# A change to a kernel

A Trainium2 kernel in raw Bass. Each change is traced through the code before it is run; then its result is given, and at the end why.

## The inputs

From the reference program:

~~~python
D_MODEL = 2048
BATCH = 1
SEQ = 256
DEPTH = 2
CHUNK = 64
Q_BLOCK = 128
SB_HEADS = 6
SB_HEAD_DIM = 128
SB_WIDTH = SB_HEADS * SB_HEAD_DIM
SSM_WIDTH = D_MODEL // 4
SSM_GROUP = 16
SSM_GROUPS = SSM_WIDTH // SSM_GROUP
SSM_STATE = 64
DSA_HEADS = 6
DSA_HEAD_DIM = 128
DSA_WIDTH = DSA_HEADS * DSA_HEAD_DIM
IDX_HEADS = 16
IDX_DIM = 64
DSA_MAX_TOPK = 256
REL_BUCKETS = 32
REL_MAX_DIST = 128
D_MIX = SB_WIDTH + SSM_WIDTH + DSA_WIDTH
D_FF = 5504
CONV_WIDTH = 3
N_MOD = 6
LN_EPS = 1e-5
DEEPNORM_ALPHA = (2 * DEPTH) ** 0.25
DEEPNORM_BETA = (8 * DEPTH) ** -0.25
IN_SIZES = (SB_WIDTH, SB_WIDTH, SB_WIDTH, SSM_WIDTH, DSA_WIDTH, DSA_WIDTH, DSA_WIDTH,
            IDX_HEADS * IDX_DIM, IDX_DIM, IDX_HEADS)
IN_COLS = sum(IN_SIZES)
IN_SPLIT_POINTS = tuple(int(s) for s in np.cumsum(IN_SIZES)[:-1])
kernel_name = "hybrid_sb_s5_dsa_deepnorm_adaln_trunk"
_drawn_inputs = setup_inputs
def setup_inputs(seed: int = 0) -> dict:
    key = jax.random.key(seed)
    ks = jax.random.split(key, 25)
    f32 = jnp.float32
    L, G, P, Hc = DEPTH, SSM_GROUPS, SSM_STATE, SSM_GROUP
    def nrm(k, shape, s):
        return jax.random.normal(k, shape, f32) * s
    n_idx = jnp.arange(P, dtype=f32)
    return {
        "x": nrm(ks[0], (BATCH, SEQ, D_MODEL), 1.0),
        "c": nrm(ks[1], (BATCH, D_MODEL), 1.0),
        "w_ada": nrm(ks[2], (L, D_MODEL, N_MOD * D_MODEL), 0.5 * D_MODEL ** -0.5),
        "b_ada": nrm(ks[3], (L, N_MOD * D_MODEL), 0.01),
        "w_in": nrm(ks[4], (L, D_MODEL, IN_COLS), D_MODEL ** -0.5),
        "w_out": nrm(ks[5], (L, D_MIX, D_MODEL), DEEPNORM_BETA * D_MIX ** -0.5),
        "ssm_a_re": -0.5 + nrm(ks[6], (L, G, P), 0.01),
        "ssm_a_im": math.pi * n_idx + nrm(ks[7], (L, G, P), 0.01),
        "ssm_log_dt": jax.random.uniform(ks[8], (L, G), f32, math.log(1e-3), math.log(1e-1)),
        "ssm_b_re": nrm(ks[9], (L, G, P, Hc), (2 * Hc) ** -0.5),
        "ssm_b_im": nrm(ks[10], (L, G, P, Hc), (2 * Hc) ** -0.5),
        "ssm_c_re": nrm(ks[11], (L, G, Hc, P), 0.5 ** 0.5),
        "ssm_c_im": nrm(ks[12], (L, G, Hc, P), 0.5 ** 0.5),
        "ssm_d": nrm(ks[13], (L, G, Hc), 1.0),
        "w_glu": nrm(ks[14], (L, SSM_WIDTH, SSM_WIDTH), SSM_WIDTH ** -0.5),
        "b_glu": nrm(ks[15], (L, SSM_WIDTH), 0.01),
        "rel_bias": nrm(ks[16], (REL_BUCKETS, DSA_HEADS), 0.2),
        "ln1_g": 1.0 + nrm(ks[17], (L, D_MODEL), 0.02),
        "ln1_b": nrm(ks[18], (L, D_MODEL), 0.02),
        "w_up": nrm(ks[19], (L, D_MODEL, 2 * D_FF), D_MODEL ** -0.5),
        "conv_w": nrm(ks[20], (L, CONV_WIDTH, 2 * D_FF), CONV_WIDTH ** -0.5),
        "conv_b": nrm(ks[21], (L, 2 * D_FF), 0.01),
        "w_down": nrm(ks[22], (L, D_FF, D_MODEL), DEEPNORM_BETA * D_FF ** -0.5),
        "ln2_g": 1.0 + nrm(ks[23], (L, D_MODEL), 0.02),
        "ln2_b": nrm(ks[24], (L, D_MODEL), 0.02),
    }
def setup_inputs(seed=0):
    import zlib
    import numpy as np
    out = dict(_drawn_inputs(seed))
    spreads = {}
    factors = {'b_ada': 4.092,
     'ssm_a_re': 200.0,
     'b_glu': 64.0,
     'rel_bias': 4.14,
     'conv_b': 8.0,
     'ssm_a_im': 18.599,
     'ssm_log_dt': 18.862,
     'ssm_b_re': 29.649,
     'ssm_b_im': 29.496,
     'ssm_c_re': 28.2,
     'ssm_c_im': 29.598}
    for name, (base, spread) in spreads.items():
        noise = np.random.default_rng([zlib.crc32(name.encode()), seed]).standard_normal(out[name].shape)
        drawn = base * np.exp(spread * noise) if base else spread * noise
        out[name] = jnp.asarray(drawn.astype(out[name].dtype))
    for name, factor in factors.items():
        out[name] = (out[name] * factor).astype(out[name].dtype)
    return out
~~~

## The kernel

This version passes the check below. Parts that the changes do not touch are left out, as marked.

~~~python
import math
from contextlib import ExitStack
import numpy as np
import concourse.bass as bass
from concourse import mybir
F32 = mybir.dt.float32
F32R = mybir.dt.float32r
I32 = mybir.dt.int32
ALU = mybir.AluOpType
ACT = mybir.ActivationFunctionType
AX = mybir.AxisListType
ds = bass.ds
P = 128
T = 256
D = 2048
DT = D // P
DEPTH = 2
# ... lines 18 to 24 left out
CH = DT * P
ALPHA = (2 * DEPTH) ** 0.25
SCALE = P ** -0.5
# ... lines 28 to 38 left out
PHASES = [("in", IN_UNITS), ("out", DT // 2), ("upA", FA), ("dnA", DT), ("upB", FB), ("dnB", DT)]
# ... lines 40 to 51 left out
BASE = bases()
def ada_counts(l, name):
    n = dict(PHASES)[name]
    if name == "in":
        if l == 0:
            return [2] * 3 + [1] * 10 + [2] * 11 + [0]
        return [2] * 3 + [0] * 10 + [2] * 6 + [1] * 4 + [0, 0]
    if name == "out":
        return [2] * 3 + [1] * (n - 4) + [0]
# ... lines 61 to 67 stand in the diff
    for l in range(DEPTH):
        for name, _ in PHASES:
            first[l, name] = at
            at += sum(ada_counts(l, name))
    return first, at
ADA_FIRST, ADA_ALL = ada_order()
assert ADA_ALL == (DEPTH * 6 - 2) * DT, ADA_ALL
# ... lines 75 to 91 left out
def chunk_sizes(name, j):
    if name == "in":
        return (CH, DT * 16) if j == TAIL0 else (CH, CH)
    if name == "dnA":
        return 11 * P, 11 * P
    if name == "dnB":
        return 11 * P, 10 * P
    return CH, CH
def trunk(nc, xT, pack, w_ada, w_in, w_tail, w_out, w_up, w_dnA, w_dnB, ssm_w, w_glu, rel, onehot, out):
# ... lines 101 to 103 left out
    with top:
        def sb(st, name, cols, dt=F32):
            return st.enter_context(nc.sbuf_tensor(name, [P, cols], dt))
        def sem(name):
            return top.enter_context(nc.semaphore(name))
        raw = [sb(top, f"raw{i}", 2 * CH) for i in range(2)]
        hi = [sb(top, f"hi{i}", CH, F32R) for i in range(2)]
        lo = [sb(top, f"lo{i}", CH, F32R) for i in range(2)]
        ada_w = [sb(top, f"ada_w{i}", D) for i in range(2)]
        ada_acc = sb(top, "ada_acc", D)
        uh = sb(top, "uh", DT * T, F32R)
        ul = sb(top, "ul", DT * T, F32R)
# ... lines 116 to 194 left out
        fsum = sb(st, "fsum", T)
        fsq = sb(st, "fsq", T)
        shift = sb(st, "shift", T)
        var = sb(st, "var", T)
        xsq = sb(st, "xsq", 4 * T)
# ... lines 200 to 204 left out
        ps = [top.enter_context(nc.psum_tensor(f"bank{i}", [P, 512], F32)) for i in range(8)]
# ... lines 206 to 216 left out
        x_landed, pack_landed, rel_landed, out_stored = sem("x_landed"), sem("pack_landed"), sem("rel_landed"), sem("out_stored")
        raw_landed = [sem(f"raw_landed{i}") for i in range(2)]
        ada_landed = [sem(f"ada_landed{i}") for i in range(2)]
        start_landed = [sem(f"start_landed{i}") for i in range(START_RING)]
        start_used = sem("start_used")
        raw_used = sem("raw_used")
        ada_used = sem("ada_used")
        hi_ready, lo_ready = sem("hi_ready"), sem("lo_ready")
        hi_passed, chunk_done = sem("hi_passed"), sem("chunk_done")
        in_taken = sem("in_taken")
        out_taken = sem("out_taken")
        acc_clear, acc_ready, acc_summed, mod_taken = sem("acc_clear"), sem("acc_ready"), sem("acc_summed"), sem("mod_taken")
        cond_sig, cond_ready, const_ready = sem("cond_sig"), sem("cond_ready"), sem("const_ready")
        relb_ready, bias_rows, bias_copied, bias_stored = sem("relb_ready"), sem("bias_rows"), sem("bias_copied"), sem("bias_stored")
        s5_par, tables_ready = sem("s5_par"), sem("tables_ready")
        ssm_landed, cproj_ready = sem("ssm_landed"), sem("cproj_ready")
        rot_ready, rot_used = sem("rot_ready"), sem("rot_used")
        bu_done, bu_taken, h_ready, y_read, y_taken = (
            sem("bu_done"), sem("bu_taken"), sem("h_ready"), sem("y_read"), sem("y_taken"))
        gelu_sq, gelu_arg, gelu_sig, gelu_done = sem("gelu_sq"), sem("gelu_arg"), sem("gelu_sig"), sem("gelu_done")
        glu_landed, z_done, z_sig, glu_done = sem("glu_landed"), sem("z_done"), sem("z_sig"), sem("glu_done")
        iw_turned, iw_ready = sem("iw_turned"), sem("iw_ready")
        idx_done, idx_relu, idx_used = sem("idx_done"), sem("idx_relu"), sem("idx_used")
        sel_ready, bias_landed, bm_ready = sem("sel_ready"), sem("bias_landed"), sem("bm_ready")
# ... lines 241 to 247 stand in the diff
        uf_ready, uh_ready = sem("uf_ready"), sem("uh_ready")
        ul_ready, ul3_ready = sem("ul_ready"), sem("ul3_ready")
        x_ready, xv_ready, res_stored, res_landed = (
            sem("x_ready"), sem("xv_ready"), sem("res_stored"), sem("res_landed"))
        y_ready, conv_done, sig_ready, hf_ready, hh_ready, hl_ready = (
            sem("y_ready"), sem("conv_done"), sem("sig_ready"), sem("hf_ready"), sem("hh_ready"), sem("hl_ready"))
        block = top.enter_context(nc.Block())
        def slots(eng, l, name, slot):
# ... lines 256 to 261 left out
            j = {"upA": 1, "upB": 1, "out": 3, "dnA": 2, "dnB": 5}.get(name, 0)
# ... lines 263 to 279 left out
        def units_before(l, name):
            return sum(n for ll in range(l + 1) for nm, n in PHASES if nm != "in" and BASE[ll, nm] < BASE[l, name])
# ... lines 282 to 301 left out
        def unit_source(l, name, j, jj):
# ... lines 303 to 306 left out
            src = {"out": w_out, "upA": w_up, "upB": w_up, "dnA": w_dnA, "dnB": w_dnB}[name]
# ... lines 308 to 313 left out
        def _(sp_):
            sp_.dma_start(pk[:], pack).then_inc(pack_landed, 16)
            for n in range(START):
                if n >= START_RING:
                    sp_.wait_ge(start_used, n - START_RING + 1)
                m, kt = n // DT, n % DT
                sp_.dma_start(start_slot(n), w_ada[0, kt * P:(kt + 1) * P, m * D:(m + 1) * D]).then_inc(
# ... lines 321 to 323 left out
            def load_unit(l, name, j, jj):
                m = BASE[l, name] + j
                mm = BASE[l, name] + jj
# ... lines 327 to 331 left out
                sp_.dma_start(raw[mm % 2][:, 0:n], unit_source(l, name, j, jj)).then_inc(raw_landed[mm % 2], 16)
            def load_ada(a, p, first_a):
# ... lines 334 to 337 left out
                if isinstance(a, int):
                    m, kt = a // DT + 2, a % DT
                    src = w_ada[m // 6, kt * P:(kt + 1) * P, (m % 6) * D:(m % 6 + 1) * D]
# ... lines 341 to 346 left out
            for l in range(DEPTH):
                for name, n in PHASES:
                    def slot(j, jj):
# ... lines 350 to 355 left out
                        if name == "in":
                            if jj == 0:
                                if l:
                                    sp_.wait_ge(chunk_done, 2 * BASE[l, "in"])
# ... lines 360 to 380 left out
        def _(pe):
            mm = nc.tensor.matmul
# ... lines 383 to 387 left out
            def sum_acc(n):
                pe.wait_ge(acc_ready, n + 1)
                take_bank(7, mod_taken, n + 1)
                for t in range(DT):
                    last = mm(ps[7][:, t:t + 1], ada_acc[:, t * P:(t + 1) * P], ones[:, 0:1], start=True, stop=True)
                last.then_inc(acc_summed, 1)
            def unit(l, name, j, jj, wait_groups=(), between=()):
                m = BASE[l, name] + j
                p = (BASE[l, name] + jj) % 2
# ... lines 397 to 399 left out
                else:
                    pe.wait_ge(out_taken, j + (units_before(l, name) + 1))
                down = name in ("dnA", "dnB")
                for c in range(2):
                    tokens = name == "in" and DV0 <= jj < HEAD0
                    bank = ps[2 * p] if down or c == 0 else ps[2 * p + 1]
# ... lines 406 to 408 left out
                    ah, al = (hh, hl) if down else (uh, ul)
# ... lines 410 to 412 left out
                    pe.wait_ge(hi_ready, m * 2 + (c + 1))
                    for part, wt in (("hi", hi[c]), ("lo", lo[c])):
                        if part == "lo":
                            pe.wait_ge(lo_ready, m * 2 + (c + 1))
                        for k, kt in enumerate(order):
                            if part == "hi":
# ... lines 419 to 421 left out
                            for act in ((ah, al) if part == "hi" else (ah,)):
                                begin = part == "hi" and k == 0 and act is ah and not ((down or tokens) and c == 1)
                                end = part == "lo" and k == kts - 1 and not ((down or tokens) and c == 0)
                                a = act[:, (kt0 + kt) * T:(kt0 + kt + 1) * T]
                                w = wt[:, kt * cols:(kt + 1) * cols]
                                if tokens:
                                    for t in range(2):
                                        last = mm(ps[2 * p + t][:, 0:T], a[:, t * P:(t + 1) * P], w, start=begin,
                                                  stop=end, skip_group_check=True)
                                else:
                                    last = mm(bank[0:cols, 0:T], w, a, start=begin, stop=end, skip_group_check=True)
                        last.then_inc(hi_passed if part == "hi" else chunk_done, 1)
# ... lines 434 to 436 left out
            def s5_in(l, k):
# ... lines 438 to 444 left out
                for i in range(2):
                    b = (2 * k + i) % 4
                    for part in range(2):
                        last = mm(ps[4 + i][:, part * T:(part + 1) * T],
                                  ssm[32 * b:32 * b + 32, part * 512 + a * P:part * 512 + (a + 1) * P],
                                  ssmu[32 * b:32 * b + 32, a * T:(a + 1) * T], start=True, stop=True)
                last.then_inc(bu_done, 1)
            def s5_out(l, k):
# ... lines 453 to 458 left out
                for i in range(2):
                    s = 2 * k + i
                    b = s % 4
                    for part in range(2):
                        last = mm(ps[7][32 * b:32 * b + 32, 0:T],
                                  ssm[:, 1024 + part * 512 + s * 32:1024 + part * 512 + (s + 1) * 32],
                                  X2[:, i * 2 * T + part * T:i * 2 * T + (part + 1) * T],
                                  start=part == 0, stop=part == 1, skip_group_check=True)
                last.then_inc(y_read, 1)
            def glu(l, half):
# ... lines 469 to 472 left out
                for i in range(2):
                    for kt in range(4):
                        last = mm(ps[6][:, i * T:(i + 1) * T], wglu[:, kt * 512 + (2 * half + i) * P:][:, 0:P],
                                  mix[:, (MIX_SSM + kt) * T:(MIX_SSM + kt + 1) * T], start=kt == 0, stop=kt == 3,
                                  skip_group_check=True)
                last.then_inc(z_done, 1)
            def index_head(l, h):
# ... lines 480 to 485 left out
                mm(ps[4 + h % 2][:, 0:P], q[:, 0:P], ikk[r:r + 64, 0:P], start=True, stop=True)
                mm(ps[4 + h % 2][:, P:3 * P], q[:, P:T], ikk[r:r + 64, 0:T], start=True,
                   stop=True).then_inc(idx_done, 1)
            def turn_index_weights(l):
                pe.wait_ge(in_taken, 2 * (l * IN_UNITS + TAIL0 + 1))
                take_bank(6, iw_ready, l + 1)
                for t in range(2):
                    last = nc.tensor.transpose(ps[6][:, 16 * t:16 * (t + 1)], iwT[0:16, t * P:(t + 1) * P],
                                               ident[0:16, 0:16])
                last.then_inc(iw_turned, 1)
            def scores(l, n):
# ... lines 497 to 500 left out
                mm(ps[4 + n % 2][:, 0:P], q[:, 0:P], k[:, 0:P], start=True, stop=True)
                mm(ps[4 + n % 2][:, P:3 * P], q[:, P:T], k, start=True, stop=True).then_inc(s_done, 1)
            def turn(l, n):
# ... lines 504 to 506 left out
                for i in range(3):
                    last = nc.tensor.transpose(ps[6][:, i * P:(i + 1) * P], wq[:, i * P:(i + 1) * P], ident)
                last.then_inc(t_done, 1)
            def values(l, n):
# ... lines 511 to 515 left out
                mm(ps[7][:, 0:T], v[:, 0:P], w[:, 0:T], start=True, stop=False, skip_group_check=True)
                mm(ps[7][:, P:T], v[:, T:T + P], w[:, T:3 * P], start=False, stop=True,
                   skip_group_check=True).then_inc(pv_done, 1)
# ... lines 519 to 534 left out
            def first_unit(l, name, i):
                m = BASE[l, name]
                if name == "upA":
                    pe.wait_ge(out_taken, units_before(l, name) + 1)
                last = [None, None]
                def product(c, w, act, kt, ends=False):
                    last[c] = mm(ps[2 * (m % 2) + c][:, 0:T], w[:, kt * P:(kt + 1) * P], act[:, kt * T:(kt + 1) * T],
                                 start=kt == 0 and w is hi[c] and act is uh, stop=ends, skip_group_check=True)
                for g in range(4):
                    for c, w, ready in ((0, hi[0], hi_ready), (0, lo[0], lo_ready), (1, hi[1], hi_ready)):
                        if g == 0:
                            pe.wait_ge(ready, m * 2 + c + 1)
                        for kt in range(4 * g, 4 * g + 4):
                            if w is hi[0]:
                                pe.wait_ge(uh_ready, DT * i + kt + 1)
                            product(c, w, uh, kt)
                for c in range(2):
                    for kt in range(12):
                        if c == 0 and kt % 4 == 0:
                            pe.wait_ge(ul_ready, 3 * i + kt // 4 + 1)
                        product(c, hi[c], ul, kt)
                pe.wait_ge(lo_ready, m * 2 + 2)
                for kt in range(DT):
                    product(1, lo[1], uh, kt)
                pe.wait_ge(ul3_ready, i + 1)
                for c in range(2):
                    for kt in range(12, DT):
                        product(c, hi[c], ul, kt, kt == DT - 1)
# ... lines 563 to 568 stand in the diff
                mm(ps[4][:, 0:T], mean_w[:], fsum[:], start=True, stop=True).then_inc(mean_done, 1)
            def norm(i):
# ... lines 571 to 576 stand in the diff
            for h in range(HEADS):
                take_bank(4 + h % 2, bias_copied, h + 1)
                mm(ps[4 + h % 2][:, 0:384], rel_b[0:32, h * P:(h + 1) * P], oneh[0:32, :], start=True,
                   stop=True).then_inc(bias_rows, 1)
            pe.wait_ge(const_ready, 1)
            sum_acc(0)
            sum_acc(1)
# ... lines 584 to 592 stand in the diff
                    else:
                        waits = ()
                    def slot(j, jj):
                        mo = module_ends(l, name, jj)
                        between = []
                        if pending[0] is not None:
                            between.append((sum_acc, (pending[0],)))
                            pending[0] = None
                        if mo is not None and name == "out":
# ... lines 602 to 608 stand in the diff
                                 between)
                        if name == "in":
                            side(l, jj)
                        if (name, jj) in (("out", 2), ("dnB", 4)):
                            shift_mean(2 * l + (name == "dnB"))
                        if name in ("out", "dnB") and jj == n - 1:
                            norm(2 * l + (name == "dnB"))
                        if mo is not None and name == "dnB":
                            sum_acc(mo + 2)
                        elif mo is not None and name != "out":
# ... lines 619 to 624 left out
        def _(act):
            A = nc.scalar.activation
            def round_chunk(nxt, j, c):
                if nxt is None:
                    return
                l, name, jj = nxt
                m = BASE[l, name] + j
                mm_ = BASE[l, name] + jj
                if c == 0:
                    act.wait_ge(raw_landed[mm_ % 2], (m - mm_ % 2) * 8 + 16)
                if not (isinstance(m, int) and m == 0):
                    act.wait_ge(hi_passed, m * 2 + (c - 1))
                    act.wait_ge(lo_ready, m * 2 + (c - 1))
                a, b = chunk_sizes(name, jj)
                o, n = (0, a) if c == 0 else (a, b)
                A(hi[c][:, 0:n], raw[mm_ % 2][:, o:o + n], ACT.Copy).then_inc(hi_ready, 1)
            def take_in(l, jj, c):
                m = BASE[l, "in"] + jj
                bank = ps[2 * (m % 2) + c]
                act.wait_ge(chunk_done, 2 * m + (2 if DV0 <= jj < HEAD0 else c + 1))
# ... lines 645 to 649 left out
                elif jj == TAIL0:
                    to = ikk[:] if c == 0 else iwT[0:16, :]
                elif jj < DV0:
                    to = iq[:, (k - 2 * IQ0) * T:(k - 2 * IQ0 + 1) * T]
                elif jj < HEAD0:
# ... lines 655 to 673 left out
            def side(l, k):
                if k == TAIL0 + 1:
                    act.wait_ge(iw_turned, l + 1)
                    A(iw[:], ps[6][:, 0:32], ACT.Copy).then_inc(iw_ready, 1)
# ... lines 678 to 680 left out
                for h in INDEX_AT.get(k, ()):
# ... lines 682 to 685 left out
                    A(idx_buf[h % 4][:, 0:384], ps[4 + h % 2][:, 0:384], ACT.Relu,
# ... lines 687 to 690 left out
                if k in GLU_AT:
                    half = k - GLU_AT[0]
                    act.wait_ge(z_done, l * 2 + half + 1)
                    for i in range(2):
                        mt = 2 * half + i
                        last = A(gtmp[:, mt * T:(mt + 1) * T], ps[6][:, i * T:(i + 1) * T], ACT.Sigmoid,
                                 bias=par("bglu", l * 4 + mt))
                    last.then_inc(z_sig, 1)
                n = k - HEAD0 - 1
                if 0 <= n - 1 < NH:
                    g = l * NH + n - 1
                    act.wait_ge(t_done, g + 1)
                    if n - 1 >= 2:
                        act.wait_ge(pv_done, g - 1)
# ... lines 705 to 715 stand in the diff
                A(uh[:, 0:MIX_SSM * T], mix[:, 0:MIX_SSM * T], ACT.Copy).then_inc(mixh_ready, 1)
            def modulate(i, last):
                def residual(t):
                    xt = x[:, t * T:(t + 1) * T]
                    act.wait_ge(uf_ready, 4 * i + t // 4 + 1)
                    ins = A(xt, xt, ACT.Copy, scale=ALPHA) if i == 0 else A(
                        xt, xt, ACT.Identity, scale=lng[:, t:t + 1], bias=lnb[:, t:t + 1])
                    if t == X_ACT - 1:
                        ins.then_inc(x_ready, 1)
                for g in range(4):
                    act.wait_ge(n_ready, 4 * i + g + 1)
                    if last:
                        for t in range(4 * g, 4 * g + 2):
                            ins = A(x[:, t * T:(t + 1) * T], x[:, t * T:(t + 1) * T], ACT.Identity,
                                    scale=lng[:, t:t + 1], bias=lnb[:, t:t + 1])
                        ins.then_inc(x_ready, 1)
                        continue
                    for t in range(4 * g, 4 * g + 4):
                        ins = A(uh[:, t * T:(t + 1) * T], x[:, t * T:(t + 1) * T], ACT.Identity,
# ... lines 735 to 737 left out
                if not last:
# ... lines 739 to 744 left out
            def norm(i):
                A(nmx[:, 0:1], ones[:, 0:1], ACT.Sqrt)
                act.wait_ge(mean_done, 2 * i + 2)
                A(mean[:], ps[4][:, 0:T], ACT.Copy).then_inc(mean_ready, 1)
                A(var[:], ps[4][:, 0:T], ACT.Square).then_inc(mean_taken, 1)
                act.wait_ge(var_ready, i + 1)
                A(std[:], var[:], ACT.Sqrt, bias=eps[:, 0:1]).then_inc(std_ready, 1)
            def gate_h(l, name, j, jj):
                p = (BASE[l, name] + jj) % 2
                act.wait_ge(conv_done, j + (l * FT + (FA if name == "upB" else 0) + 1))
                A(sg[p][:], yb[p][:, 0:T], ACT.Sigmoid).then_inc(sig_ready, 1)
            def round_h(l, name, j, jj):
                p = (BASE[l, name] + jj) % 2
# ... lines 758 to 763 left out
            for h in range(HEADS):
                act.wait_ge(bias_rows, h + 1)
                A(skew[:, h * 384:(h + 1) * 384], ps[4 + h % 2][:, 0:384], ACT.Copy).then_inc(bias_copied, 1)
# ... lines 767 to 774 left out
            for l in range(DEPTH):
                for name, n in PHASES:
                    def slot(j, jj):
                        nxt = phase_next(l, name, jj)
                        nj = None if nxt is None else (j + 1 if nxt[1] == name and nxt[0] == l else 0)
                        m = BASE[l, name] + j
                        p = (BASE[l, name] + jj) % 2
                        round_chunk(nxt, nj, 0)
                        if name == "in":
                            early_side(l, jj)
# ... lines 785 to 790 stand in the diff
                            for c in range(2):
                                if c == 0 and jj:
                                    gate_h(l, name, j - 1, jj - 1)
                                act.wait_ge(chunk_done, m * 2 + (c + 1))
                                w2 = pk[:, ds(f + (COLS["cw"] + (l * 3 + 2) * 2 * FT + c * FT), 1)]
                                b = pk[:, ds(f + (COLS["cb"] + l * 2 * FT + c * FT), 1)]
                                ins = A(yb[p][:, c * T:(c + 1) * T], ps[2 * p + c][:, 0:T], ACT.Identity,
# ... lines 798 to 802 left out
                            ins.then_inc(y_ready, 1)
# ... lines 804 to 808 left out
                        if (name, jj) in (("out", 2), ("dnB", 4)):
                            i = 2 * l + (name == "dnB")
                            act.wait_ge(mean_done, 2 * i + 1)
                            A(shift[:], ps[4][:, 0:T], ACT.Copy, scale=4.0).then_inc(shift_ready, 1)
                    slots(act, l, name, slot)
                    if name == "in":
                        for k in range(IN_UNITS, IN_UNITS + 3):
# ... lines 816 to 822 stand in the diff
                        modulate(2 * l + 1, False)
                    if name == "dnB":
                        norm(2 * l + 1)
                        modulate(2 * l + 2, l == DEPTH - 1)
                        if l < DEPTH - 1:
                            store_residual(l + 1)
            act.wait_ge(res_stored, 16 * DEPTH)
            act.wait_ge(bias_stored, 16 * HEADS)
        @block.gpsimd
        def _(pool):
# ... lines 833 to 857 left out
            def small_tables(l):
                for tab, first in ((E1, 0), (E16, 4)):
# ... lines 860 to 864 left out
                    for i in range(4):
# ... lines 866 to 871 left out
                        ins = rotate(c[:, :, w:2 * w], s[:, :, w:2 * w], c[:, :, 0:w], s[:, :, 0:w], bc, bs, t1, t2)
# ... lines 873 to 899 left out
            def rest_u(i):
                for g in range(3):
                    pool.wait_ge(uf_ready, 4 * i + g + 1)
                    pool.wait_ge(uh_ready, DT * i + 4 * (g + 1))
                    tt(group(ul, g), group(uf, g), group(uh, g).bitcast(F32), ALU.subtract).then_inc(ul_ready, 1)
            def add_tiles(to, a):
                tt(xsq[:, 0:2 * T], a[:, 0:2 * T], a[:, 2 * T:4 * T], ALU.add)
                pool.drain()
                return tt(to[:], xsq[:, 0:T], xsq[:, T:2 * T], ALU.add)
            def statistics(l, name):
                i = 2 * l + (name == "dnB")
                tiles = 2 if name == "out" else 1
                done = units_before(l, name) + 3
                pool.wait_ge(out_taken, done + 4 // tiles - 1)
                add_tiles(fsum, group(x, 0)).then_inc(sum_ready, 1)
# ... lines 915 to 918 left out
                add_tiles(fsum, group(x, 0))
                pool.drain()
                tt(xsq[:], group(x, 0), group(x, 0), ALU.mult)
                pool.drain()
                add_tiles(fsq, xsq)
                pool.drain()
                first, units = 4 // tiles, dict(PHASES)[name] - 1
                with pool.Fori(0, units - first) as k:
                    pool.wait_ge(out_taken, k + (done + first))
                    for c in range(tiles):
                        xt = x[:, ds((k * tiles + 4 + c) * T, T)]
                        tt(xt, xt, shift[:], ALU.subtract)
                        pool.drain()
                        tt(xsq[:, 0:T], xt, xt, ALU.mult)
                        tt(fsum[:], fsum[:], xt, ALU.add)
                        pool.drain()
                        tt(fsq[:], fsq[:], xsq[:, 0:T], ALU.add)
                        pool.drain()
                pool.sem_inc(tiles_summed, 1)
# ... lines 938 to 943 stand in the diff
            for l in range(DEPTH):
                if l:
                    pool.wait_ge(chunk_done, 2 * BASE[l, "in"])
                else:
                    pool.wait_ge(bias_stored, 16 * HEADS)
                small_tables(l)
# ... lines 950 to 977 left out
                for name, _ in PHASES[1:]:
# ... lines 979 to 981 left out
                    if name in ("out", "dnB"):
                        i = 2 * l + (name == "dnB")
# ... lines 984 to 988 left out
        def _(dve):
            V = nc.vector
            tt, ts, stt = V.tensor_tensor, V.tensor_scalar, V.scalar_tensor_tensor
            n2 = DEPTH * 16
            def rest_chunk(nxt, j, c):
                if nxt is None:
                    return
                l, name, jj = nxt
                m = BASE[l, name] + j
                mm_ = BASE[l, name] + jj
                dve.wait_ge(hi_ready, m * 2 + (c + 1))
                if not (isinstance(m, int) and m == 0):
                    dve.wait_ge(chunk_done, m * 2 + (c - 1))
                a, b = chunk_sizes(name, jj)
                o, n = (0, a) if c == 0 else (a, b)
                tt(lo[c][:, 0:n], raw[mm_ % 2][:, o:o + n], hi[c][:, 0:n].bitcast(F32),
                   ALU.subtract).then_inc(lo_ready, 1)
                if c == 1:
                    dve.wait_ge(lo_ready, m * 2 + 2)
                    dve.sem_inc(raw_used, 1)
            def add_ada(l, name, j, jj):
                for a, p, kt in ada_at(l, name, j, jj):
# ... lines 1011 to 1015 left out
                    if isinstance(a, int) and a % DT == 0 and name == "in":
                        dve.wait_ge(acc_summed, a // DT + 2)
                        ins = ts(ada_acc[:], ada_w[p][:], cond[:, 0:1], None, ALU.mult)
                    else:
                        ins = stt(out=ada_acc[:], in0=ada_w[p][:], scalar=cond[:, ds(kt, 1)], in1=ada_acc[:],
                                  op0=ALU.mult, op1=ALU.add)
                    ins.then_inc(ada_used, 1)
# ... lines 1023 to 1030 left out
            def take_mod(n):
                dve.wait_ge(acc_summed, n + 1)
                tt(mod[:, n * DT:(n + 1) * DT], ps[7][:, 0:DT], par("b_ada", n * DT, DT), ALU.add).then_inc(mod_taken, 1)
                dve.drain()
            def derive(l, which):
# ... lines 1036 to 1039 left out
                elif which == "gate_m":
                    ts(gate[:], mv(2), 1.0, None, ALU.add)
                elif which == "gate_f":
                    ts(gate[:], mv(5), 1.0, None, ALU.add)
                else:
                    g, b = ("g1", "b1") if which[:3] == "ln1" else ("g2", "b2")
                    last = which[:3] == "ln2" and l == DEPTH - 1
                    g, b = par(g, l * DT, DT), par(b, l * DT, DT)
                    if which.endswith("own"):
                        ts(lng[:], g, 1.0 if last else ALPHA, None, ALU.mult)
                        ts(lnb[:], b, 1.0 if last else ALPHA, None, ALU.mult)
                    elif not last:
# ... lines 1052 to 1059 left out
            def modulate(i, last):
# ... lines 1061 to 1064 left out
                else:
                    dve.sem_inc(n_ready, 4)
                for g in range(4):
# ... lines 1068 to 1073 left out
                    for t in range(4 * g + 2 * last, 4 * g + 4):
                        xt = x[:, t * T:(t + 1) * T]
                        if last:
                            ins = ts(xt, xt, lng[:, t:t + 1], lnb[:, t:t + 1], ALU.mult, ALU.add)
                        else:
                            ins = ts(uf[:, t * T:(t + 1) * T], xt, modA[:, t:t + 1], modB[:, t:t + 1], ALU.mult, ALU.add)
                    ins.then_inc(xv_ready if last else uf_ready, 1)
            def rest_u3(i):
                dve.wait_ge(uf_ready, 4 * i + 4)
                dve.wait_ge(uh_ready, DT * (i + 1))
                tt(group(ul, 3), group(uf, 3), group(uh, 3).bitcast(F32), ALU.subtract).then_inc(ul3_ready, 1)
                for t in range(X_ACT, DT):
                    xt = x[:, t * T:(t + 1) * T]
                    if i:
                        ins = ts(xt, xt, lng[:, t:t + 1], lnb[:, t:t + 1], ALU.mult, ALU.add)
# ... lines 1089 to 1102 stand in the diff
                tt(var[:], ps[5][:, 0:T], var[:], ALU.subtract).then_inc(var_ready, 1)
                v = by_tile(group(x, 0))
                tt(v, v, mean[:].unsqueeze(1).to_broadcast([P, 4, T]), ALU.subtract)
                dve.drain()
            def s5_views(k):
                e = k % 2
                c = [Ec[e][:, i * T:(i + 1) * T].unsqueeze(1).to_broadcast([P, 2, T]) for i in range(2)]
# ... lines 1110 to 1113 left out
            def s5_scan(l, k):
# ... lines 1115 to 1120 left out
                for i in range(2):
                    b = ps[4 + i][:, 0:512].rearrange("p (r t) -> p r t", r=2)
                    tt(x1[i], b, c[i], ALU.mult)
                    ins = tt(x2[i], b, s[i], ALU.mult)
                ins.then_inc(bu_taken, 1)
# ... lines 1126 to 1136 left out
            def s5_turn(k):
# ... lines 1138 to 1141 left out
                for i in range(2):
                    ins = tt(x1[i], x1[i], s[i], ALU.mult)
                ins.then_inc(rot_used, 1)
                dve.drain()
                for i in range(2):
                    tt(x2[i][:, 0, :], x2[i][:, 0, :], x1[i][:, 1, :], ALU.subtract)
                    ins = tt(x2[i][:, 1, :], x2[i][:, 1, :], x1[i][:, 0, :], ALU.add)
                ins.then_inc(h_ready, 1)
            def early_side(l, k):
                if k in range(S5_AT + 2, S5_AT + 9, 2):
                    a = (k - S5_AT - 2) // 2
                    dve.wait_ge(y_read, l * 8 + 2 * (a + 1))
                    stt(out=mix[:, (MIX_SSM + a) * T:(MIX_SSM + a + 1) * T], in0=ssmu[:, a * T:(a + 1) * T],
                        scalar=par("d", l * 4 + a), in1=ps[7][:, 0:T], op0=ALU.mult, op1=ALU.add).then_inc(y_taken, 1)
# ... lines 1156 to 1179 left out
            def side(l, k):
# ... lines 1181 to 1203 left out
                if 0 <= n < NH:
# ... lines 1205 to 1209 left out
                    ins = stt(out=zm[:], in0=ps[4 + n % 2][:, 0:384], scalar=SCALE, in1=extra, op0=ALU.mult, op1=ALU.add)
                    if n < HEADS:
# ... lines 1212 to 1215 left out
                        ins = ts(nmx[:], mx[:], -1.0, None, ALU.mult)
                    ins.then_inc(z_ready, 1)
                if 0 <= n - 2 < NH:
# ... lines 1219 to 1223 left out
                    V.tensor_copy(mix[:, t * T:(t + 1) * T], ps[7][:, 0:T]).then_inc(pv_taken, 1)
            def rest_mix(l, parts):
                for i, a, b in parts:
                    dve.wait_ge(mixh_ready, 4 * l + i + 1)
                    tt(ul[:, a * T:b * T], mix[:, a * T:b * T], uh[:, a * T:b * T].bitcast(F32),
                       ALU.subtract).then_inc(mixl_ready, 1)
# ... lines 1230 to 1312 left out
            def multiply_h(l, name, j, jj):
                p = (BASE[l, name] + jj) % 2
# ... lines 1315 to 1319 left out
            def rest_h(l, name, j, jj):
                p = (BASE[l, name] + jj) % 2
# ... lines 1322 to 1324 left out
            for h in range(HEADS):
                ins = V.tensor_copy(rel_b[0:32, h * P:(h + 1) * P], rel_sb[0:32, h:h + 1].to_broadcast([32, P]))
            ins.then_inc(relb_ready, 1)
            dve.wait_ge(pack_landed, 16)
            dve.wait_ge(cond_sig, 1)
            tt(cond[:], par("c", 0, DT), sigc[:], ALU.mult).then_inc(out_taken, 2)
            dve.drain()
            s5_params()
            for n in range(START):
                m, kt = n // DT, n % DT
                dve.wait_ge(start_landed[n % START_RING], 16 * (n // START_RING + 1))
                if kt == 0:
                    if m:
                        dve.wait_ge(acc_summed, m)
                    ins = ts(ada_acc[:], start_slot(n), cond[:, kt:kt + 1], None, ALU.mult)
                else:
                    ins = stt(out=ada_acc[:], in0=start_slot(n), scalar=cond[:, kt:kt + 1], in1=ada_acc[:],
                              op0=ALU.mult, op1=ALU.add)
                ins.then_inc(start_used, 1)
                dve.wait_ge(start_used, n + 1)
                if kt == DT - 1:
                    dve.sem_inc(acc_ready, 1)
# ... lines 1347 to 1356 left out
            for l in range(DEPTH):
                for name, n in PHASES:
# ... lines 1359 to 1365 left out
                    if name == "dnB":
                        derive(l, "ln2 own")
                    def slot(j, jj):
                        nxt = phase_next(l, name, jj)
                        nj = None if nxt is None else (j + 1 if nxt[1] == name and nxt[0] == l else 0)
                        m = BASE[l, name] + j
                        p = (BASE[l, name] + jj) % 2
                        up = name in ("upA", "upB")
                        normed = name in ("out", "dnB") and jj == n - 1
                        mo = module_ends(l, name, jj)
                        if name == "out" and mo is not None:
                            dve.sem_inc(acc_ready, 1)
                        ada_first = name == "in" and mo is not None
# ... lines 1379 to 1385 stand in the diff
                        if up and jj:
                            multiply_h(l, name, j - 1, jj - 1)
                        scanned = name == "in" and S5_AT <= jj <= S5_AT + 8
                        if name == "in":
                            early_side(l, jj)
                        if not scanned and late is None and not ada_first:
                            add_ada(l, name, j, jj)
                        if up and jj:
                            rest_h(l, name, j - 1, jj - 1)
                        if not normed and not (up and jj == n - 1):
                            rest_chunk(nxt, nj, 1)
                        if late is not None:
                            take_mod(late)
                        if name == "dnA" and jj == 0:
                            derive(l, "gate_f")
                        if name == "dnB" and jj == 0:
                            derive(l, "ln2")
                        if (scanned or late is not None) and not ada_first:
                            add_ada(l, name, j, jj)
                        if mo is not None and name != "out":
                            if not ada_first:
                                dve.sem_inc(acc_ready, 1)
# ... lines 1408 to 1410 left out
                        elif name in ("upA", "upB"):
# ... lines 1412 to 1414 left out
                            for tap in (1, 0):
                                for c in range(2):
# ... lines 1417 to 1419 left out
                                    ins = stt(out=y, in0=ps[2 * p + c][:, 0:T - d], scalar=w, in1=y, op0=ALU.mult, op1=ALU.add)
                                if tap:
                                    dve.drain()
                            ins.then_inc(conv_done, 1)
                            dve.wait_ge(conv_done, q + 1)
                            dve.sem_inc(out_taken, 1)
# ... lines 1426 to 1429 left out
                        else:
                            tiles = 2 if name == "out" else 1
                            for c in range(tiles):
                                dve.wait_ge(chunk_done, m * 2 + (c + 1 if tiles == 2 else 2))
                                xt = x[:, ds((j * tiles + c) * T, T)]
                                ins = stt(out=xt, in0=ps[2 * p + c][:, 0:T], scalar=gate[:, ds(j * tiles + c, 1)], in1=xt,
                                          op0=ALU.mult, op1=ALU.add)
                                if c == tiles - 1:
                                    ins.then_inc(out_taken, 1)
                                if normed:
# ... lines 1440 to 1461 stand in the diff
                        norm(i - 1)
                        modulate(i, i == 2 * DEPTH)
                        if i < 2 * DEPTH:
                            rest_chunk(phase_next(l, name, n - 1), 0, 1)
                            rest_u3(i)
                        if name == "dnB" and pending[0] is not None:
# ... lines 1468 to 1484 left out
def kernel(x, c, w_ada, b_ada, w_in, w_out, ssm_a_re, ssm_a_im, ssm_log_dt, ssm_b_re, ssm_b_im, ssm_c_re, ssm_c_im,
# ... lines 1486 to 1490 left out
    def chunks(w, cols):
        w = w[:, :, cols] if cols is not None else w
        l, k, n = w.shape
        return w.reshape(l, k // P, P, n // P, P).transpose(0, 3, 2, 1, 4)
    def pairs(ch):
        l, n, p, kt, m = ch.shape
        return arr(ch.reshape(l, n // 2, 2, p, kt, m).transpose(0, 1, 3, 2, 4, 5).reshape(l, n // 2, p, 2 * kt * m))
# ... lines 1498 to 1532 left out
        sbm, adm, np.eye(P, dtype=np.float32)], 1))
    assert pack.shape[1] == NPACK
    ssm_w = np.zeros((L, P, 4, 512), np.float32)
    for part, b in enumerate((ssm_b_re, ssm_b_im)):
# ... lines 1537 to 1540 left out
    for part, b in enumerate((ssm_c_re, ssm_c_im)):
# ... lines 1542 to 1548 left out
    ins = [("xT", xT), ("pack", pack), ("w_ada", arr(w_ada)), ("w_in", w_in_u), ("w_tail", w_tail), ("w_out", w_out_u),
# ... lines 1550 to 1552 left out
    arrays = {f"in_{n}": a for n, a in ins}
    args = [nc.dram_tensor(f"in_{n}", a.shape, F32, kind="ExternalInput").ap() for n, a in ins]
# ... lines 1555 to 1559 left out
~~~

## The check

Each version is built for the chip and then run in the instruction-level simulator with its race detector on. The run must end, and the outputs must be finite and agree with the reference within bounds. A version can fail by a data race, a semaphore race, a deadlock, NaN or inf, wrong values, a read of memory that it has not written, or a refusal by the build. The simulator fills memory that was never written with NaN and refuses most reads of bytes that still belong to an earlier tile. The race detector takes semaphore waits and drains, with what follows from them, as order. Queue order serves between TensorE's matmuls and transposes, except in the row-tile case below; on another engine it does not order a compute instruction's write after an earlier compute instruction's read, whatever the distance. It also counts as data races, when nothing orders them, two engines on one PSUM bank and 32-partition quadrant, reads included; two matmuls from different row tiles of one tiling mode into one bank and quadrant; and two Pool instructions in which different Q7 cores both read or both write the same 16 partitions, the cores being counted from each operand's start partition. A wait on an engine's compute instruction covers its earlier compute instructions. Most reads of SBUF or PSUM bytes last written under another tensor's name are refused, padding included.

## Change 1, to the kernel above

~~~diff
--- before.py
+++ after.py
@@ -61,7 +61,7 @@
     if name == "upA" or (name == "upB" and l == 0):
         return [0] + [1] * 16 + [0] * (n - 17)
     if name in ("dnA", "dnB") and l == 0:
-        return [0, 2] + [1] * 14
+        return [0, 2, 2] + [1] * 12 + [0] if name == "dnB" else [0, 2] + [1] * 14
     return [0] * n
 def ada_order():
     first, at = {}, 0
@@ -241,7 +241,7 @@
         s_done, z_ready, p_ready, w_ready = sem("s_done"), sem("z_ready"), sem("p_ready"), sem("w_ready")
         t_done, wT_ready, pv_done, pv_taken = sem("t_done"), sem("wT_ready"), sem("pv_done"), sem("pv_taken")
         mixh_ready, mixl_ready = sem("mixh_ready"), sem("mixl_ready")
-        sum_ready, mean_done, sq_done = sem("sum_ready"), sem("mean_done"), sem("sq_done")
+        sum_ready, fsq_ready, mean_done, sq_done = sem("sum_ready"), sem("fsq_ready"), sem("mean_done"), sem("sq_done")
         shift_ready, tiles_summed, mean_ready, mean_taken = (
             sem("shift_ready"), sem("tiles_summed"), sem("mean_ready"), sem("mean_taken"))
         var_ready, std_ready, cen_ready, n_ready = sem("var_ready"), sem("std_ready"), sem("cen_ready"), sem("n_ready")
@@ -563,6 +563,24 @@
                     last[c].then_inc(hi_passed, 1)
                     pe.wait_ge(hi_passed, m * 2 + c + 1)
                     pe.sem_inc(chunk_done, 1)
+            def first_out(l):
+                m = BASE[l, "out"]
+                pe.wait_ge(out_taken, units_before(l, "out") + 1)
+                last = [None, None]
+                for i, (a, b) in enumerate(((6, 10), (10, 14), (14, 16), (0, 6))):
+                    pe.wait_ge(mixl_ready, 4 * l + i + 1)
+                    for c in range(2):
+                        for w, acts, ready in ((hi[c], (uh, ul), hi_ready), (lo[c], (uh,), lo_ready)):
+                            if i == 0:
+                                pe.wait_ge(ready, m * 2 + c + 1)
+                            for kt in range(a, b):
+                                for u in acts:
+                                    last[c] = mm(ps[2 * (m % 2) + c][:, 0:T], w[:, kt * P:(kt + 1) * P],
+                                                 u[:, kt * T:(kt + 1) * T], start=kt == 6 and w is hi[c] and u is uh,
+                                                 stop=kt == 5 and w is lo[c], skip_group_check=True)
+                last[1].then_inc(hi_passed, 2)
+                pe.wait_ge(hi_passed, m * 2 + 2)
+                pe.sem_inc(chunk_done, 2)
             def shift_mean(i):
                 pe.wait_ge(sum_ready, 2 * i + 1)
                 take_bank(4, shift_ready, i + 1)
@@ -571,6 +589,7 @@
                 pe.wait_ge(sum_ready, 2 * i + 2)
                 take_bank(4, mean_taken, i + 1)
                 mm(ps[4][:, 0:T], mean_w[:], fsum[:], start=True, stop=True).then_inc(mean_done, 1)
+                pe.wait_ge(fsq_ready, i + 1)
                 take_bank(5, var_ready, i + 1)
                 mm(ps[5][:, 0:T], mean_w[:], fsq[:], start=True, stop=True).then_inc(sq_done, 1)
             pe.wait_ge(relb_ready, 1)
@@ -584,9 +603,7 @@
             pending = [None]
             for l in range(DEPTH):
                 for name, n in PHASES:
-                    if name == "out":
-                        waits = ((0, 0, mixl_ready, 4 * l + 3), (0, 10, mixl_ready, 4 * l + 4))
-                    elif name == "dnA":
+                    if name == "dnA":
                         waits = ((0, 0, hl_ready, l * FT + FA - 1), (1, FA - 12, hl_ready, l * FT + FA))
                     elif name == "dnB":
                         waits = ((0, 0, hl_ready, (l + 1) * FT - 1), (1, FB - 12, hl_ready, (l + 1) * FT))
@@ -602,7 +619,9 @@
                             between.append((sum_acc, (mo + 2,)))
                         if name == "in" and S5_AT < jj <= S5_AT + 8:
                             between.append((s5_out, (l, jj - S5_AT - 1)))
-                        if name in ("in", "upA") and jj == 0:
+                        if name == "out" and jj == 0:
+                            first_out(l)
+                        elif name in ("in", "upA") and jj == 0:
                             first_unit(l, name, 2 * l + (name == "upA"))
                         else:
                             unit(l, name, j, jj, waits if jj == 0 else (),
@@ -705,11 +724,11 @@
                     else:
                         act.wait_ge(y_taken, 4 * (l + 1))
                     A(wT[(n - 1) % 2][:], ps[6][:, 0:384], ACT.Copy).then_inc(wT_ready, 1)
-            def round_mix(l):
+            def round_mix(l, parts):
                 act.wait_ge(chunk_done, 2 * (BASE[l, "in"] + IN_UNITS))
                 act.wait_ge(glu_done, l + 1)
                 act.wait_ge(pv_taken, l * NH + HEADS)
-                for a, b in ((6, 10), (10, 14), (14, 16)):
+                for a, b in parts:
                     A(uh[:, a * T:b * T], mix[:, a * T:b * T], ACT.Copy).then_inc(mixh_ready, 1)
             def round_mix_end(l):
                 act.wait_ge(pv_taken, (l + 1) * NH)
@@ -785,6 +804,8 @@
                             take_in(l, jj, 0)
                             round_chunk(nxt, nj, 1)
                             take_in(l, jj, 1)
+                            if jj == n - 1:
+                                round_mix(l, ((6, 10),))
                             side(l, jj)
                         elif name in ("upA", "upB"):
                             f = j + (FA if name == "upB" else 0)
@@ -816,7 +837,7 @@
                             early_side(l, k)
                             side(l, k)
                             if k == IN_UNITS:
-                                round_mix(l)
+                                round_mix(l, ((10, 14), (14, 16)))
                         round_mix_end(l)
                     if name == "out":
                         norm(2 * l)
@@ -938,6 +959,8 @@
             def centre(i):
                 pool.wait_ge(mean_ready, i + 1)
                 for g in range(1, 4):
+                    if g == 3:
+                        pool.wait_ge(fsq_ready, i + 1)
                     v = by_tile(group(x, g))
                     tt(v, v, mean[:].unsqueeze(1).to_broadcast([P, 4, T]), ALU.subtract).then_inc(cen_ready, 1)
             rest_u(0)
@@ -1089,14 +1112,18 @@
                     else:
                         ins = ts(xt, xt, ALPHA, None, ALU.mult)
                 ins.then_inc(xv_ready, 1)
-            def tile_statistics(t):
+            def tile_statistics(t, last):
                 xt = x[:, t * T:(t + 1) * T]
                 tt(xt, xt, shift[:], ALU.subtract)
                 dve.drain()
+                ins = tt(fsum[:], fsum[:], xt, ALU.add)
+                if last:
+                    ins.then_inc(sum_ready, 1)
                 tt(xsq[:, 0:T], xt, xt, ALU.mult)
-                tt(fsum[:], fsum[:], xt, ALU.add)
-                dve.drain()
-                return tt(fsq[:], fsq[:], xsq[:, 0:T], ALU.add)
+                dve.drain()
+                ins = tt(fsq[:], fsq[:], xsq[:, 0:T], ALU.add)
+                if last:
+                    ins.then_inc(fsq_ready, 1)
             def norm(i):
                 dve.wait_ge(mean_taken, i + 1)
                 dve.wait_ge(sq_done, i + 1)
@@ -1379,7 +1406,7 @@
                         if ada_first:
                             add_ada(l, name, j, jj)
                             dve.sem_inc(acc_ready, 1)
-                        if not normed:
+                        if not (normed and name == "dnB"):
                             rest_chunk(nxt, nj, 0)
                         late = pending[0]
                         pending[0] = None
@@ -1440,22 +1467,21 @@
                                     if c == 0:
                                         dve.wait_ge(tiles_summed, 2 * l + (name == "dnB") + 1)
                                     dve.drain()
-                                    ins = tile_statistics(j * tiles + c)
-                                    if c == tiles - 1:
-                                        ins.then_inc(sum_ready, 1)
-                                    elif name == "out":
+                                    tile_statistics(j * tiles + c, c == tiles - 1)
+                                    if c < tiles - 1 and name == "out":
                                         take_mod(mo + 2)
                                         derive(l, "ln1")
-                            if normed:
+                            if normed and name == "dnB":
                                 rest_chunk(nxt, nj, 0)
                             dve.drain()
                     slots(dve, l, name, slot)
                     if name == "in":
+                        rest_mix(l, ((0, 6, 10),))
                         for k in range(IN_UNITS, IN_UNITS + 3):
                             early_side(l, k)
                             side(l, k)
                             if k == IN_UNITS:
-                                rest_mix(l, ((0, 6, 10), (1, 10, 14), (2, 14, 16)))
+                                rest_mix(l, ((1, 10, 14), (2, 14, 16)))
                         rest_mix(l, ((3, 0, 6),))
                     if name in ("out", "dnB"):
                         i = 2 * l + 1 + (name == "dnB")
~~~

### Trace

1. Hunks in order.
 - `ada_counts`: layer 0 `dnB` becomes `[0, 2, 2] + [1] * 12 + [0]`.
 - New semaphore `fsq_ready`.
 - New PE function `first_out`: banks `ps[2*(m%2)+c]`, `hi`, `lo`, `uh`, `ul`, `mixl_ready`, `hi_passed`, `chunk_done`.
 - PE `norm` waits `fsq_ready`.
 - The `out` waits tuple goes; slot 0 of `out` calls `first_out`.
 - ACT `round_mix` takes parts; (6,10) moves to the last `in` slot, the rest stays at k == 25.
 - Pool `centre` waits `fsq_ready` before group 3.
 - DVE `tile_statistics` signals `sum_ready` before the square.
 - DVE `rest_chunk(nxt, nj, 0)` moves to the start of the last `out` slot.
 - DVE `rest_mix((0,6,10))` moves ahead of the k loop.

2. Ada counts. The new list has 3+12+1 = 16 entries with sum 4+12 = 16; the old had 2+14 = 16 entries with sum 16. The assert on `ADA_ALL` holds, since `first` only uses the sums. `slots` starts its repeated part at 5 for `dnB`; entries 5 to 14 are all 1, and 15 stands alone as the `normed` slot. Does the module end signal still come? `module_ends` is not printed. The `out` phase already has last count 0 and uses `mo` in slot 7 (`take_mod(mo + 2)` under `normed`), so an empty last slot is a shape it already handles there. The `dnB` case stays unseen, a small residual risk.

3. Phase bases. `in` has 25 units: 4 index, 2 SSM, 1 tail, 6 value, 12 head units, so HEAD0 = 13 and NH = 12. `BASE[0,"out"]` = 25, so `first_out` uses banks 2 and 3, last used by `in` unit 23. Its `out_taken` wait is 1, met by the initial increment of 2, so it does not free those banks. The first `mixl_ready` wait, 4l+1, must do so. ACT runs `take_in(24, 1)`, then `round_mix(l, ((6, 10),))` with an increment of `mixh_ready`; a wait on it covers the earlier ACT reads of units 23 and 24. DVE waits `mixh_ready` 4l+1, then increments `mixl_ready`; PE waits for that. The chain is complete, also for unit 26 on banks 0 and 1.

4. Does the earlier `round_mix` wait on something ACT itself must still do? It sits before ACT `side(l, 24)`. `chunk_done` 50 is unit 24's second product, already awaited by `take_in`. `pv_taken` 6 comes from DVE at n-2 = 5, k = 21, and needs ACT's `wT` at k = 20. `glu_done` needs ACT's sigmoid at `GLU_AT`, whose value and Pool part are left out. ACT waits all `y_taken` at its first head turn (k = 15), so the SSM outputs exist by then; nothing printed puts the GLU at 24 or later. No printed cycle results, with the unseen constant noted.

5. Overwrites in `uh` and `ul` tiles 6 to 9. ACT writes `uh` after `chunk_done` reached 2*(BASE+25), so every `in` product has read `uh` and `ul`. DVE writes `ul` after `mixh_ready`, which carries that order. DVE's added wait comes after its own slot 24, and ACT satisfies it without DVE's help beyond k = 21.

6. Counts. ACT increments `mixh_ready` in order (6,10), (10,14), (14,16), (0,6); DVE parts 0, 1, 2, 3 wait 4l+1 to 4l+4 in that order and increment `mixl_ready` likewise. `first_out` uses the same ranges with 4l+i+1, so each range is ready when read, hi and rest both.

7. Arithmetic of `first_out`. For i = 0, c = 0: `hi[0]` with `uh`, kt = 6, has start true; the next product, `ul` kt 6, has start false and accumulates. c = 1 starts on its own bank. The Trainium skill states that a start clears bits over its own 2 KiB bank only, so the two open groups do not disturb each other. Ranges cover 6..9, 10..13, 14..15, 0..5: all sixteen. Products are hi·uh, hi·ul, lo·uh, as in `unit`. Stop falls at kt 5 on `lo[c]`, the last one. Weight slices of 128 columns suit `CH` = 2048.

8. Semaphores there. Before it `hi_passed` and `chunk_done` are 50. `last[1]` is the last matmul issued, and matmuls complete in program order, so its increment to 52 covers both chunks. ACT's rounding of unit 26 chunk 0 waits 51 and passes at 52, when `hi[0]` is free. PE then waits 52 and adds 2 to `chunk_done`, ordered behind the old increments and before later ones. DVE's waits 51 and 52 are met.
 Does PE wait on anything needing those increments? `hi_ready` 52 for unit 25 needs `hi_passed` 50; `lo_ready` 52 needs `chunk_done` 50; `mixl_ready` 4l+4 needs `chunk_done` 50 and side work up to k = 27. None needs 51.

9. `between` is ignored at `out` slot 0. Is a sum pending there? Layer 0 `in` totals reach 16 at slot 12 and 32 at slot 20; layer 1 reaches 16 at slot 17. All drain into the next `in` slots, and `out` ends at slot 7. Nothing is dropped.

10. `tile_statistics`. Subtract, drain, add to `fsum` (signal on the last tile), square into `xsq`, drain, add to `fsq`. Both adds read settled data. Between tiles 14 and 15 the caller's `dve.drain()` orders `fsum`, `fsq` and `xsq`. Tile 15 is `last` for `out` (c = 1) and `dnB` (c = 0), giving one increment per norm: `fsq_ready` i+1 agrees. `sum_ready` goes 2i+1 from Pool, then 2i+2 from DVE behind `tiles_summed`.

11. The mean now arrives while DVE may still square tile 15. Who writes `x` then? Pool `centre` groups 1 and 2 touch tiles 4 to 11, settled before `sum_ready`. Group 3 holds tiles 12 to 15 and waits `fsq_ready`, whose instruction stands after the square and a drain. DVE's own group 0 subtraction waits `sq_done`. The PE product on `fsq` waits `fsq_ready`. ACT writes `mean` and `var`, which the statistics never read.

12. `rest_chunk` at the start of `out` slot 7, for `upA` unit 0 (m' = 33 in layer 0): waits `hi_ready` 67 and `chunk_done` 65, the first chunk of unit 32. PE's unit 32 needs `out_taken` 8 = 2+6, already given, and `lo_ready` 64, written in slot 6. Its `sum_acc` needs `acc_ready`, incremented before this point. ACT's rounding needs `hi_passed` 65, `lo_ready` 65 and the raw load, freed by `raw_used` from slot 5. `lo_ready` 65 is exactly what is at issue: c = 0 asks `m * 2 + (c - 1)` = 65.

13. That last number needs care: for m' = 33, c - 1 = -1 gives 65, not 67. `lo_ready` after slot 6 is unit 32 complete, 2*33 = 66, so 65 is met, and PE's need for unit 32 is at most 66, also met. The 64 in step 12 was one unit short. DVE then raises `lo_ready` to 67, and chunk 1 follows after `norm`, as before. No deadlock.

14. Weighing: no fault is seen. The riskiest access is Pool's group 3 write against DVE's read of tile 15, closed by `pool.wait_ge(fsq_ready, i + 1)`. Next is bank reuse in `first_out`, closed by the `mixl_ready` 4l+1 wait. Remaining doubt lies in the unprinted `module_ends`, `ada_at` and `GLU_AT`; a fault there would most likely be a deadlock. The forecast is a pass.

Verdict before the run: it passes the check (chance of passing: 83 in 100).

### Result

The version passed the check.

## Why change 1 passed

A near version failed with a data race:

~~~text
RaceCondition: Single-core race (core 0)
WRITE(x) without proper synchronization with prior op READ(x) which is DVE instruction #604, but this WRITE is only synchronized with DVE instructions through #603.
Prior Instruction I-17630 : DVE TensorTensor out=[dt.float32@xsq_set:[[1024, 128], [1, 256]]] in=[dt.float32@x_set+3840:[[4096, 128], [1, 256]], dt.float32@x_set+3840:[[4096, 128], [1, 256]]] op=AluOpType.mult 
Current Instruction I-15866 :  PL TensorTensor out=[dt.float32@x_set+3072:[[4096, 128], [1, 1024]]] in=[dt.float32@x_set+3072:[[4096, 128], [1, 1024]], dt.float32@mean_set:[[256, 128], [0, 4], [1, 256]]] op=AluOpType.subtract  update:S[cen_ready]++1
~~~

From that version to this one:

~~~diff
--- before.py
+++ after.py
@@ -960,4 +960,6 @@
                 pool.wait_ge(mean_ready, i + 1)
                 for g in range(1, 4):
+                    if g == 3:
+                        pool.wait_ge(fsq_ready, i + 1)
                     v = by_tile(group(x, g))
                     tt(v, v, mean[:].unsqueeze(1).to_broadcast([P, 4, T]), ALU.subtract).then_inc(cen_ready, 1)
~~~

The change splits the last tile's signals. In `tile_statistics` the `fsum` add now carries `sum_ready`, and the square `tt(xsq[:, 0:T], xt, xt, ALU.mult)` is issued after it. PE can form the mean and ACT can raise `mean_ready` while DVE still reads tile 15. Pool's `centre` then overwrites `x`.

The near version lacked the wait before group 3. Its message names the pair: DVE #604 reads `x_set+3840`, which is 15 × 256, tile 15. Pool writes 1024 elements from `x_set+3072`, tiles 12 to 15. Pool was ordered with DVE only through #603, likely the `fsum` add.

In this version `pool.wait_ge(fsq_ready, i + 1)` stands before group 3. `fsq_ready` is raised by the last `fsq` add, issued after the square and a `dve.drain()`, so the wait covers the read. Groups 1 and 2 need no such wait: tiles 4 to 11 had their last statistics access before `sum_ready`. The old code put `sum_ready` on the `fsq` add itself, so `mean_ready` already implied the square was finished. PE's `fsq` product has its own `fsq_ready` wait.

The deciding rule comes from the check: a wait on an engine's compute instruction covers it and its earlier compute instructions, not later ones. The message applies it.

On a chip. No chip run of this version is shown, and a pass in the simulator leaves that open.

The trace in hindsight. The forecast was right. Step 11 decided it: it named the square of tile 15 against group 3 (tiles 12 to 15) and the `fsq_ready` wait that closes it, the very pair of the near run.

Step 12 is false where it says PE's unit 32 needs "`lo_ready` 64": by `m * 2 + (c + 1)` it needs 65 and 66. Step 13 corrects this to 66, which slot 6 supplies.

Step 5 is false where it says that ACT meets DVE's added wait "without DVE's help beyond k = 21". In layer 0, `round_mix` waits for `chunk_done` 50, so PE must finish unit 24, which needs `lo_ready` 50 from DVE's slot 23. That slot also comes before the added wait, so no cycle follows.

Steps 2 and 4 rested on the unprinted `module_ends` and `GLU_AT`. The pass settles both doubts for this simulated run, the empty last `dnB` slot and the earlier `round_mix`. Step 4's DVE slot numbers also leaned on ACT's `n`, since DVE's is left out.

To carry over. When a semaphore increment moves to an earlier instruction, list every access issued after it on that engine, and follow the semaphore's chain to each other engine that overwrites those bytes, reads what those accesses write or, in PSUM, touches the same bank and 32-partition quadrant; each must be ordered behind them, as by a wait on a later signal.
